# A change to a kernel

A Trainium2 kernel in Tile. Each change is traced through the code before it is run; then its result is given, and at the end why.

## The inputs

From the reference program:

~~~python
D_MODEL = 1024
BATCH = 1
SEQ = 512
DEPTH = 2
N_MEM = 256
HEAD_DIM = 64
MIX_WIDTH = D_MODEL
MEM_HEADS = 4
MEM_WIDTH = MEM_HEADS * HEAD_DIM
MAIN_WIDTH = MIX_WIDTH - MEM_WIDTH
SB_HEADS = MAIN_WIDTH // HEAD_DIM
CONV_WIDTH = 3
D_FF = -(-8 * D_MODEL // (3 * 256)) * 256
N_A_LAYERS = DEPTH // 2
N_B_LAYERS = DEPTH - N_A_LAYERS
BLOCK_Q = 128
EPS = 1e-6
kernel_name = "shortconv_stickbreaking_yoco_hybrid"
_drawn_inputs = setup_inputs
def setup_inputs(seed: int = 0) -> dict:
    key = jax.random.key(seed)
    ks = jax.random.split(key, 16)
    f32 = jnp.float32
    def nrm(k, shape, fan_in):
        return jax.random.normal(k, shape, f32) * (fan_in ** -0.5)
    def gain(k, shape):
        return jnp.ones(shape, f32) + 0.02 * jax.random.normal(k, shape, f32)
    x = jax.random.normal(ks[0], (BATCH, SEQ, D_MODEL), f32)
    mem = jax.random.normal(ks[1], (BATCH, N_MEM, D_MODEL), f32)
    return {
        "x": x,
        "mem": mem,
        "mix_norm": gain(ks[2], (DEPTH, D_MODEL)),
        "a_in": nrm(ks[3], (N_A_LAYERS, D_MODEL, 3 * MAIN_WIDTH + MEM_WIDTH), D_MODEL),
        "conv_w": nrm(ks[4], (N_A_LAYERS, CONV_WIDTH, MAIN_WIDTH), CONV_WIDTH),
        "b_in": nrm(ks[5], (N_B_LAYERS, D_MODEL, MAIN_WIDTH + MEM_WIDTH), D_MODEL),
        "kv_norm": gain(ks[6], (D_MODEL,)),
        "w_kv_shared": nrm(ks[7], (D_MODEL, 2 * MAIN_WIDTH), D_MODEL),
        "w_mem_kv": nrm(ks[8], (DEPTH, D_MODEL, 2 * MEM_WIDTH), D_MODEL),
        "w_o": nrm(ks[9], (DEPTH, MIX_WIDTH, D_MODEL), MIX_WIDTH),
        "ffn_norm": gain(ks[10], (DEPTH, D_MODEL)),
        "w_gate": nrm(ks[11], (DEPTH, D_MODEL, D_FF), D_MODEL),
        "w_up": nrm(ks[12], (DEPTH, D_MODEL, D_FF), D_MODEL),
        "w_down": nrm(ks[13], (DEPTH, D_FF, D_MODEL), D_FF),
        "mem_norm": gain(ks[14], (D_MODEL,)),
        "final_norm": gain(ks[15], (D_MODEL,)),
    }
def setup_inputs(seed=0):
    import zlib
    import numpy as np
    out = dict(_drawn_inputs(seed))
    spreads = {}
    factors = {'kv_norm': 19.279, 'ffn_norm': 3.429, 'mem_norm': 8.0, 'final_norm': 8.218}
    for name, (base, spread) in spreads.items():
        noise = np.random.default_rng([zlib.crc32(name.encode()), seed]).standard_normal(out[name].shape)
        drawn = base * np.exp(spread * noise) if base else spread * noise
        out[name] = __import__('jax').numpy.asarray(drawn.astype(out[name].dtype))
    for name, factor in factors.items():
        out[name] = (out[name] * factor).astype(out[name].dtype)
    return out
~~~

## The kernel

This version passes the check below. Parts that the changes do not touch are left out, as marked.

~~~python
import heapq
from contextlib import ExitStack
import concourse.bass as bass
import concourse.tile as tile
from concourse import mybir
from concourse.masks import make_identity
from concourse._compat import with_exitstack
F32 = mybir.dt.float32
F32R = mybir.dt.float32r
BF16 = mybir.dt.bfloat16
AF = mybir.ActivationFunctionType
ALU = mybir.AluOpType
AX = mybir.AxisListType
P = 128
D = 1024
S = 512
NT = S // P
KT = D // P
M = 256
NM = M // P
HD = 64
MAIN = 768
MEMW = 256
PAIRS = MAIN // P
CONV = 3
EPS = 1e-6
SCALE = 0.125
HI, LO = 0, 1
A_BUFS = 25
W_BUFS = 9
RAW_BUFS = 2
T_BUFS = 9
BIG_BUFS = 2
FF_GROUPS = ((0, 4), (4, 8), (8, 11))
SEVEN = FF_GROUPS[:2]
TAIL = 3
WARM = 14, 28
STICK_PACE = 4900
MEM_PACE = 12000, 10000
TURN_PACE = 600
LAG_OUT = 8000
LAG_OUT_LATE = 6000
LAG_DOWN = 8000
LAG_MEM = 6000
LAG_NEXT = 3000
LAG_SECOND = 3000
TURN_AFTER = 2
SUM_AFTER = 5
class Lanes:
    def __init__(self):
        self.now = 0
        self.heap = []
        self.n = 0
        self.live = set()
    def spawn(self, gen, after=0):
        self.n += 1
        self.live.add(gen)
        heapq.heappush(self.heap, (self.now + after, self.n, gen))
        return gen
    def step(self, gen):
        try:
            return next(gen)
        except StopIteration:
            self.live.discard(gen)
            return None
    def pump(self):
        while self.heap and self.heap[0][0] <= self.now:
            due, n, gen = heapq.heappop(self.heap)
            wait = self.step(gen)
            if wait is not None:
                heapq.heappush(self.heap, (max(due + wait, self.now - 2000), n, gen))
    def finish(self, *gens):
        for gen in gens:
            while gen in self.live:
                self.step(gen)
        self.heap = [e for e in self.heap if e[2] in self.live]
        heapq.heapify(self.heap)
    def until(self, gen, ready):
        while not ready():
            assert gen in self.live
            self.step(gen)
@with_exitstack
def trunk(ctx: ExitStack, tc: tile.TileContext, x, mem, mix_norm, a_in, conv_w, b_in,
          kv_norm, w_kv_shared, w_mem_kv, w_o, ffn_norm, w_gate, w_up, w_down,
          mem_norm, final_norm, out):
    nc = tc.nc
    lanes = Lanes()
    const = ctx.enter_context(tc.tile_pool(name="const", bufs=1))
    wpool = ctx.enter_context(tc.tile_pool(name="wpool", bufs=2))
    apool = ctx.enter_context(tc.tile_pool(name="apool", bufs=A_BUFS))
    tpool = ctx.enter_context(tc.tile_pool(name="tpool", bufs=T_BUFS))
    small = ctx.enter_context(tc.tile_pool(name="small", bufs=8))
    ps = ctx.enter_context(tc.tile_pool(name="ps", bufs=4, space=bass.MemoryType.PSUM))
    def slot(shape, dtype, name):
        return apool.tile(shape, dtype, tag="a", name=name)
    def t2(shape, dtype, name):
        return tpool.tile(shape, dtype, tag="t2", name=name)
    def acc(name):
        return ps.tile([P, 512], F32, tag="acc", name=name, bufs=4)
    def att(name):
        return ps.tile([P, 512], F32, tag="att", name=name, bufs=4)
    def mm(dst, a, b, start, stop):
        nc.tensor.matmul(dst, a, b, start=start, stop=stop)
        n = 1
        for d in dst.shape[1:]:
            n *= d
        lanes.now += n
    def transpose(dst, src, idn):
        keep(nc.tensor.transpose(dst, src, idn))
        lanes.now += P
    ordered = [True]
    def keep(ins):
        if ordered[0]:
            tc.keep_in_program_order(ins)
    def hi_of(dst, src):
        keep(nc.scalar.activation(dst, src, AF.Copy))
    def lo_of(dst, src, hi):
        keep(nc.vector.tensor_tensor(dst, src, hi.bitcast(F32), ALU.subtract))
    nw = [0]
    def raw_tile(shape):
        nw[0] += 1
        return wpool.tile(shape, F32, tag="raw", name=f"raw{nw[0]}", bufs=RAW_BUFS)
    def big_tile(shape, dtype, name):
        return wpool.tile(shape, dtype, tag="big", name=name, bufs=BIG_BUFS)
    def split(raw, nk, n):
        nw[0] += 1
        h = wpool.tile([P, nk, n], F32R, tag="w", name=f"wh{nw[0]}", bufs=W_BUFS)
        l = wpool.tile([P, nk, n], F32R, tag="w", name=f"wl{nw[0]}", bufs=W_BUFS)
        hi_of(h, raw)
        lo_of(l, raw, h)
        return h, l
    def load_cols(w, c0, parts=1):
        raw = raw_tile([P, KT, 256])
        n = 256 // parts
        for i in range(parts):
            nc.sync.dma_start(raw[:, :, i * n:(i + 1) * n],
                              w[:, c0 + i * n:c0 + (i + 1) * n].rearrange("(k p) c -> p k c", p=P))
        return raw
    def cols(w, c0, raw=None):
        raw = load_cols(w, c0) if raw is None else raw
        return [lambda h=h: split(raw[:, :, h * P:(h + 1) * P], KT, P) for h in range(2)]
    def rows(w, pieces, c0, n):
        for i in range(0, len(pieces), 2):
            two = pieces[i:i + 2]
# ... lines 145 to 155 left out
    xt = [const.tile([P, D], F32, name=f"x{t}") for t in range(NT)]
    def load_x(t):
        nc.sync.dma_start(xt[t], x[0, t * P:(t + 1) * P, :])
    ident = const.tile([P, P], F32, name="ident")
    make_identity(nc, ident)
    minus_half = const.tile([P, 1], F32, name="minus_half")
    nc.gpsimd.memset(minus_half, -0.5)
    m_rows = const.tile([16, P], F32, name="m_rows")
# ... lines 164 to 170 left out
    NP = 50
    p_rows = const.tile([NP, P], F32, name="p_rows")
# ... lines 173 to 177 left out
    def warm_up(n):
        for i in range(n):
            transpose(warm[:, i % 4 * P:(i % 4 + 1) * P], ident, ident)
    def columns(src, n, name):
        b = att(f"tr_{name}")
        transpose(b[:, :n], src, ident[:n, :n])
        c = const.tile([P, n], F32, name=name)
        keep(nc.vector.tensor_copy(c, b[:, :n]))
        return c
# ... lines 187 to 190 left out
    def load_table(func, after):
        nc.scalar.activation(small.tile([P, 1], F32, tag="table", name=f"table_{func}"), after, func)
    def sum_tile(name):
        return small.tile([P, 2], F32, tag="ss", name=f"ss_{name}")
    def square_sum(ss, xrow, hf, name, dve=False):
        row = xrow[:, hf * 512:(hf + 1) * 512]
        junk = tpool.tile([P, 512], BF16, tag="junk", name=f"junk_{name}{hf}", bufs=2)
        if dve:
            keep(nc.vector.scalar_tensor_tensor(junk, row, 1.0 / D, row, ALU.mult, ALU.mult,
                                                accum_out=ss[:, hf:hf + 1]))
        else:
            keep(nc.scalar.activation(junk, row, AF.Square, scale=1.0 / 32.0, accum_out=ss[:, hf:hf + 1]))
    def rstd_of(ss, name):
        m = small.tile([P, 1], F32, tag="ms", name=f"ms_{name}")
        keep(nc.vector.tensor_scalar(m, ss[:, 0:1], ss[:, 1:2], EPS, ALU.add, ALU.add))
        r = small.tile([P, 1], F32, tag="rstd", name=f"rstd_{name}")
        nc.gpsimd.tensor_tensor(r, m, minus_half, ALU.pow)
        return r
    class Feat:
        def __init__(self, name, width):
            self.per = 1024 // width
            self.name = name
            self.t = [[slot([P, self.per, width], F32R, f"{name}{hl}{g}")
                       for g in range(KT // self.per)] for hl in "hl"]
        def at(self, kt, hl, lo, hi):
            return self.t[hl][kt // self.per][:, kt % self.per, lo:hi]
    class Normed:
        def __init__(self, into, lag, paired=False):
            self.into, self.lag, self.paired = into, lag, paired
            self.name = into[0][0].name
            self.xn = {}
            self.chains = []
        def add(self, t, src, r):
            xn = slot([P, D], F32, f"xn_{self.name}{t}")
            keep(nc.vector.tensor_scalar(xn[:, 0:512], src[:, 0:512], r, None, ALU.mult))
            keep(nc.scalar.activation(xn[:, 512:D], src[:, 512:D], AF.Copy, scale=r))
            self.xn[t] = xn
            if t % 2:
                after = self.lag + (LAG_SECOND if t > 1 else 0)
                self.chains.append([lanes.spawn(g, after + i * LAG_NEXT)
                                    for i, g in enumerate(self.turn(t // 2))])
        def turn(self, tp):
            two = [self.xn.pop(2 * tp + u) for u in range(2)]
            banks = []
            def split(i, g):
                feat, gain = self.into[i]
                parts = []
                for j in range(2):
                    k = 2 * g + j
                    parts.append([feat.at(k, hl, tp * 256, (tp + 1) * 256) for hl in (HI, LO)]
                                 + [banks[g][:, j * 256:(j + 1) * 256], gain[:, k:k + 1]])
                for group in ([parts] if self.paired else [[p] for p in parts]):
                    for h, _, src, gc in group:
                        keep(nc.scalar.activation(h, src, AF.Copy, scale=gc))
                    for h, l, src, gc in group:
                        keep(nc.vector.scalar_tensor_tensor(l, src, gc, h.bitcast(F32), ALU.mult, ALU.subtract))
            def first():
                for g in range(KT // 2):
                    b = att(f"tr_{self.name}{tp}{g}")
                    banks.append(b)
                    for j in range(2):
                        for u in range(2):
                            transpose(b[:, (2 * j + u) * P:(2 * j + u + 1) * P],
                                      two[u][:, (2 * g + j) * P:(2 * g + j + 1) * P], ident)
                    split(0, g)
                    if g < KT // 2 - 1:
                        yield TURN_PACE
            def other(i):
                for g in range(KT // 2):
                    split(i, g)
                    yield TURN_PACE
            return [first()] + [other(i) for i in range(1, len(self.into))]
    def three(dst, a, b, first, last):
        mm(dst, a(HI), b(HI), first, False)
        mm(dst, a(HI), b(LO), False, False)
        mm(dst, a(LO), b(HI), False, last)
    def by_feature(dst, w, feat, lo, hi, steps=None):
        if steps is not None:
            for n, (k, a, b) in enumerate(steps):
                mm(dst, w[a][:, k, :], feat.at(k, b, lo, hi), n == 0, n == 3 * KT - 1)
            return
        for k in range(KT):
            three(dst, lambda hl: w[hl][:, k, :], lambda hl: feat.at(k, hl, lo, hi), k == 0, k == KT - 1)
            lanes.pump()
    def as_they_come(i):
        two = lambda g, a, b: [(k, a, b) for k in (2 * g, 2 * g + 1)]
        G = range(KT // 2)
        if i:
            return ([s for g in G for s in two(g, HI, HI) + two(g, HI, LO)] +
                    [s for g in G for s in two(g, LO, HI)])
        steps = []
        for g in range(KT // 2 + 1):
            steps += (two(g, HI, HI) + two(g, LO, HI) if g < KT // 2 else []) + (two(g - 1, HI, LO) if g else [])
        return steps
    class Opening:
        def __init__(self, make, first, second):
            self.make = make
            self.first, self.second = first, second
        def prepare(self):
            self.gets = self.first() + self.second()
            self.w = [get() for get in self.gets[:2]]
        def run(self, feat, chains, order=lambda i: None):
            banks = []
            for s0, s1, need in ((0, 256, chains[0]), (256, 512, chains[1])):
                lanes.finish(need[0])
                for i in range(4):
                    if i == len(self.w):
                        self.w.append(self.gets[i]())
                    if i == len(banks):
                        banks.append(self.make(i))
                    by_feature(banks[i][:, s0:s1], self.w[i], feat, s0, s1, order(i) if s0 == 0 else None)
            return banks
    def by_token(w, pieces, c0, n, lhs, ntok, name, done, tail=1):
        banks = [acc(f"{name}{t}") for t in range(ntok)]
        got = []
        nk = sum(len(p) for p in pieces)
        at = 0
        for i, (kts, wp) in enumerate(rows(w, pieces, c0, n)):
            got.append((at, kts, wp))
            at += len(kts)
            if i >= len(pieces) - tail and i != len(pieces) - 1:
                continue
            for t in range(ntok):
                for a, ks, (wh, wl) in got:
                    for j, k in enumerate(ks):
                        three(banks[t][:, :n], lambda hl: lhs(k, hl, t), lambda hl: (wh, wl)[hl][:, j, :],
                              a + j == 0, a + j == nk - 1)
                        lanes.pump()
                if i == len(pieces) - 1:
                    done(t, banks[t])
            got = []
    def normed(t, src, into, name, dve):
        ss = sum_tile(name)
        for hf in range(2):
            square_sum(ss, src, hf, name, dve[hf])
        into.add(t, src, rstd_of(ss, name))
# ... lines 327 to 330 left out
    for t in range(2):
        for hf in range(2):
            square_sum(ss01[t], xt[t], hf, f"x{t}", hf == 1)
        r01.append(rstd_of(ss01[t], f"x{t}"))
    for t in range(2):
        nx.add(t, xt[t], r01[t])
    first = Opening(lambda i: acc(f"pa{i}"), lambda: cols(a_in[0], 3 * MAIN, first_raw[0]),
                    lambda: cols(a_in[0], MAIN, first_raw[1]))
    first.gets = first.first() + first.second()
    first.w = [first.gets[0]()]
    lanes.finish(*nx.chains[0])
    first.w.append(first.gets[1]())
    ss23 = {t: sum_tile(f"x{t}") for t in range(2, NT)}
    for t in range(2, NT):
        for hf in range(2):
            square_sum(ss23[t], xt[t], hf, f"x{t}", hf == 1)
    for t in range(2, NT):
        r = rstd_of(ss23[t], f"x{t}")
        first.w.append(first.gets[t]())
        nx.add(t, xt[t], r)
    ordered[0] = False
    memt = [slot([P, D], F32, f"mem{m}") for m in range(NM)]
    for m in range(NM):
        nc.sync.dma_start(memt[m], mem[0, m * P:(m + 1) * P, :])
    p_cols = columns(p_rows, NP, "p_cols")
    g_ffn = [p_cols[:, 0:8], p_cols[:, 8:16]]
    g_kv, cw, g_mem = p_cols[:, 16:24], p_cols[:, 24:42], p_cols[:, 42:50]
    banks = first.run(hmix, nx.chains, as_they_come)
    memT = Feat("memT", M)
    nm = Normed([(memT, g_mem)], LAG_MEM)
    for m in range(NM):
        normed(m, memt[m], nm, f"m{m}", (False, False))
    def queries(b, name):
        q = slot([P, 2, S], F32R, name)
        for hh in range(2):
            r = hh * HD
            own, other = slice(r, r + HD), slice(HD - r, P - r)
            nc.scalar.activation(q[own, hh, :], b[own, :], AF.Copy, scale=SCALE)
            nc.vector.scalar_tensor_tensor(q[other, hh, :], b[own, :], SCALE, q[own, hh, :].bitcast(F32),
                                           ALU.mult, ALU.subtract)
        return q
    def keys(b, kd, kl):
        for hh in range(2):
            r = hh * HD
            own, other = slice(r, r + HD), slice(HD - r, P - r)
            hi_of(kd[own, hh, :], b[own, :])
            hi_of(kd[other, hh, :], b[own, :])
            lo_of(kl[own, hh, :], b[own, :], kd[own, hh, :])
    def scores_of(dst, q, hh, t, kd, kl):
        mm(dst, q[:, hh, t * P:(t + 1) * P], kd, True, False)
        mm(dst, q[:, hh, t * P:(t + 1) * P], kl, False, True)
    def zero_rows(kl):
        for hh in range(2):
            nc.gpsimd.memset(kl[HD - hh * HD:P - hh * HD, hh, :].bitcast(F32), 0.0)
    def mem_kv(layer):
        mk = []
        mv = slot([P, 2, 4, 2, HD], F32R, f"mv{layer}")
        w = w_mem_kv[layer]
        for c, get in enumerate(cols(w, 0)):
            b = acc(f"mk{layer}{c}")
            by_feature(b[:, :M], get(), memT, 0, M)
            k = slot([P, 4, M], F32R, f"mk{layer}{c}")
            zero_rows(k[:, 2:4, :])
            keys(b[:, :M], k[:, 0:2, :], k[:, 2:4, :])
            mk.append(k)
        def done(t, b):
            src = b[:, :MEMW].rearrange("p (h d) -> p h d", h=4)
            hi_of(mv[:, t, :, HI, :], src)
            lo_of(mv[:, t, :, LO, :], src, mv[:, t, :, HI, :])
        by_token(w, [[0, 1, 2, 3], [4, 5, 6, 7]], MEMW, MEMW,
                 lambda k, hl, t: memT.at(k, hl, t * P, (t + 1) * P), NM, f"mv{layer}", done)
        return mk, mv
    def stacked_pv(pv, r, yf, name):
        tmp = t2([P, S], F32, f"pv_{name}")
        nc.scalar.activation(tmp[r:r + HD, :], pv[HD:P, :], AF.Copy)
        nc.vector.tensor_tensor(yf[r:r + HD, :], pv[0:HD, :], tmp[r:r + HD, :], ALU.add)
    def split_y(yf, name):
        y = slot([P, 2, S], F32R, name)
        hi_of(y[:, HI, :], yf)
        lo_of(y[:, LO, :], yf, y[:, HI, :])
        return y
    def mem_attention(qs, layer, ys, pace):
        mk, mv = mkv[layer]
        prob, pT, yfs = {}, {}, {}
        def scores(head, tp):
            pair, nm = head // 2, f"{layer}{head}{tp}"
            sc = att(f"sc{nm}")
            for u in range(2):
                t = 2 * tp + u
# ... lines 420 to 422 left out
            mx = small.tile([P, 2], F32, tag="mx", name=f"mx{nm}")
            nc.vector.tensor_reduce(mx, sc3, axis=AX.X, op=ALU.max, negate=True)
            pr = t2([P, 2, M], F32, f"pr{nm}")
            sm = small.tile([P, 2], F32, tag="sm", name=f"sm{nm}")
            for u in range(2):
                nc.scalar.activation(pr[:, u, :], sc3[:, u, :], AF.Exp, bias=mx[:, u:u + 1],
                                     accum_out=sm[:, u:u + 1])
            rs = small.tile([P, 2], F32, tag="rs", name=f"rs{nm}")
            nc.vector.reciprocal(rs, sm)
            for u in range(2):
                nc.vector.tensor_scalar(pr[:, u, :], pr[:, u, :], rs[:, u:u + 1], None, ALU.mult)
            prob[head, tp] = pr
            if (head, tp) == (3, 1):
# ... lines 436 to 478 left out
    for cc in range(3):
# ... lines 480 to 492 left out
        for c, get in enumerate(cols(a_in[0], 2 * MAIN + cc * 256)):
# ... lines 494 to 501 left out
            for k in range(1, CONV):
                nc.vector.scalar_tensor_tensor(cv, cu[:, k:k + S], cw[:, 6 * k + f:6 * k + f + 1], cv,
                                               ALU.mult, ALU.add)
        for c, get in enumerate(cols(a_in[0], cc * 256)):
            f = 2 * cc + c
            b = acc(f"bg{f}")
            by_feature(b, get(), hmix, 0, S)
            nc.vector.tensor_tensor(cg[c], b, cg[c], ALU.mult)
            ymain[f] = split_y(cg[c], f"ya{f}")
        if cc == 0:
            lanes.finish(*nm.chains[0])
            mkv.append(mem_kv(0))
            mat = lanes.spawn(mem_attention(qma, 0, ym, MEM_PACE[0]))
        if cc == 1:
            mkv.append(mem_kv(1))
    lanes.finish(mat)
    def residual(t, hf, b, ss, name):
        part = xt[t][:, hf * 512:(hf + 1) * 512]
        nc.vector.tensor_tensor(part, b, part, ALU.add)
        if ss is not None:
            square_sum(ss[t], xt[t], hf, f"{name}{t}")
    def sums(name):
        return [sum_tile(f"{name}{t}") for t in range(NT)]
    def ylhs(ys):
        return lambda k, hl, t: ys(k)[:, hl, t * P:(t + 1) * P]
    def out_proj(layer, ys, then):
        ss = sums(f"sso{layer}")
        for hf in range(2):
            def done(t, b):
                residual(t, hf, b, ss, f"o{layer}")
                if hf == 1:
                    then(t, rstd_of(ss[t], f"o{layer}{t}"))
            by_token(w_o[layer], [[6, 7], [0, 1], [2, 3], [4, 5]], hf * 512, 512, ylhs(ys), NT,
                     f"o{layer}{hf}", done, tail=TAIL if hf else 1)
    def out_proj_late(layer, ys, last, opening, then):
        for hf in range(2):
            by_token(w_o[layer], [[6, 7], [0, 1], [2, 3]], hf * 512, 512, ylhs(ys), NT,
                     f"o{layer}{hf}", lambda t, b: residual(t, hf, b, None, f"oa{layer}"))
        wp = [list(rows(w_o[layer], [[4, 5]], hf * 512, 512))[0][1] for hf in range(2)]
        last()
        opening.prepare()
        ss = sums(f"sso{layer}")
        for t in range(NT):
            for hf in range(2):
                b = acc(f"ol{layer}{t}{hf}")
                for j, k in enumerate((4, 5)):
                    three(b, lambda hl: ylhs(ys)(k, hl, t), lambda hl: wp[hf][hl][:, j, :], j == 0, j == 1)
                    lanes.pump()
                residual(t, hf, b, ss, f"ob{layer}")
            then(t, rstd_of(ss[t], f"o{layer}{t}"))
    def ffn_opening(layer):
        held = {}
        def first():
            held["g"], held["u"] = cols(w_gate[layer], 0), cols(w_up[layer], 0)
            return [held["g"][0], held["u"][0]]
        return Opening(lambda i: att(f"gu{layer}{i}"), first, lambda: [held["g"][1], held["u"][1]])
    def seven_lhs(even, odd, name):
        h0, h1 = slice(0, 256), slice(256, 512)
        sub = lambda dst, a, b: nc.vector.tensor_tensor(dst, a, b, ALU.subtract)
        diff = t2([P, S], F32, f"ns_{name}")
        n4 = t2([P, 256], F32, f"n4_{name}")
        sub(diff[:, h0], even[:, h1], odd[:, h1])
        sub(diff[:, h1], even[:, h0], even[:, h1])
        sub(even[:, h1], even[:, h0], diff[:, h0])
        sub(n4, odd[:, h0], even[:, h1])
        o, e, d = (split_y(v, f"{name}{n}") for v, n in ((odd, "o"), (even, "e"), (diff, "d")))
        n = slot([P, 2, 256], F32R, f"{name}n")
        hi_of(n[:, HI, :], n4)
        lo_of(n[:, LO, :], n4, n[:, HI, :])
        home = {"A11": (e, 0), "A12": (o, 0), "A22": (o, 1), "N1": (d, 0), "S3": (d, 1), "S2": (e, 1),
                "N4": (n, 0)}
        def at(operand, hl, t):
            y, hf = home[operand]
            return y[:, hl, hf * 256 + t * P:hf * 256 + (t + 1) * P]
        return at
    def seven_products(w, g0, lhs, name):
        n = len(lhs)
        rows4 = w[2 * g0 * P:2 * (g0 + n) * P, :].rearrange("(c two p) n -> p c two n", two=2, p=P)
        def block(i, j):
            return rows4[:, :, i, j * 512:(j + 1) * 512]
        def load(raw, first, second=None):
            tc.keep_in_program_order(nc.sync.dma_start(raw, block(*first)))
            if second is not None:
                tc.keep_in_program_order(nc.gpsimd.dma_start(raw, block(*second), accum_op=ALU.add))
            return raw
        def product(make, operand, raw):
            banks = [make(f"{operand}_{name}{t}") for t in range(2)]
            for c in range(0, n, 2):
                wp = split(raw[:, c:c + 2, :], 2, 512)
                for j in range(2):
                    for t in range(2):
                        three(banks[t], lambda hl: lhs[c + j](operand, hl, t), lambda hl: wp[hl][:, j, :],
                              c + j == 0, c + j == n - 1)
                        lanes.pump()
            return banks
        def copies(banks):
            held = [t2([P, S], F32, f"v_{name}{t}") for t in range(2)]
            for t in range(2):
                nc.scalar.activation(held[t], banks[t], AF.Copy)
            return held
        def plus(dst, raw):
            for c in range(0, n, 2):
                nc.vector.tensor_tensor(dst[:, c:c + 2, :], dst[:, c:c + 2, :], raw[:, c:c + 2, :], ALU.add)
        def onto(t, hf, v, op=ALU.add):
            part = xt[t][:, hf * 512:(hf + 1) * 512]
            nc.vector.tensor_tensor(part, part, v, op)
        shape = [P, n, 512]
        r1 = load(big_tile(shape, F32, f"b11_{name}"), (0, 0))
        r2 = load(big_tile(shape, F32, f"t1_{name}"), (0, 0), (0, 1))
        r3 = load(raw_tile(shape), (0, 1), (1, 1))
        v = copies(product(acc, "A11", r1))
        for t in range(2):
            onto(t, 0, v[t])
        u = copies(product(acc, "N1", r2))
        b3 = product(att, "S3", r3)
        plus(r1, r3)
        b2 = product(att, "S2", r1)
        w = [t2([P, S], F32, f"w_{name}{t}") for t in range(2)]
        for t in range(2):
            nc.vector.tensor_tensor(v[t], b2[t], v[t], ALU.subtract)
            nc.vector.tensor_tensor(w[t], b3[t], v[t], ALU.subtract)
        r4 = load(big_tile(shape, F32, f"b21_{name}"), (1, 0))
        b = product(acc, "A12", r4)
        for t in range(2):
            onto(t, 0, b[t])
        r5 = load(raw_tile(shape), (1, 1))
        plus(r1, r4)
        b = product(acc, "N4", r5)
        for t in range(2):
            onto(t, 1, b[t])
        b = product(att, "A22", r1)
        for t in range(2):
            onto(2 + t, 0, b[t])
        left = []
        for t in range(2):
            left += [lambda t=t: onto(t, 1, v[t])]
        for t in range(2):
            left += [lambda t=t: onto(t, 1, u[t]), lambda t=t: onto(2 + t, 1, u[t])]
        for t in range(2):
            left += [lambda t=t: onto(2 + t, 0, w[t]), lambda t=t: onto(2 + t, 1, w[t], ALU.subtract)]
        return left
    def ffn(layer, h, chains, opening, then, half=lambda t, hf: None):
        ss = sums(f"ssf{layer}")
        pending = []
        for g0, g1 in FF_GROUPS:
            hid = {}
            seven = (g0, g1) in SEVEN
            for c in range(g0, g1):
                if c == 0:
                    banks = opening.run(h, chains)
                else:
                    gg = cols(w_gate[layer], c * 256)
                    uu = cols(w_up[layer], c * 256)
                for i in range(2):
                    f = 2 * c + i
                    if c == 0:
                        bg, bu = banks[2 * i:2 * i + 2]
                    else:
                        bg, bu = att(f"g{layer}{f}"), att(f"u{layer}{f}")
                        wg, wu = gg[i](), uu[i]()
                        by_feature(bg, wg, h, 0, S)
                        by_feature(bu, wu, h, 0, S)
                    sg = t2([P, S], F32, f"sg{layer}{f}")
                    nc.scalar.activation(sg, bg, AF.Silu)
                    nc.vector.tensor_tensor(sg, sg, bu, ALU.mult)
                    for add in pending[:3]:
                        add()
                    del pending[:3]
                    if not seven:
                        hid[f] = split_y(sg, f"hid{layer}{f}")
                    elif i == 0:
                        even = sg
                    else:
                        hid[c] = seven_lhs(even, sg, f"hid{layer}{c}")
            if seven:
                pending += seven_products(w_down[layer], g0, [hid[c] for c in range(g0, g1)], f"d{layer}{g0}")
                continue
            last = g1 == 11
            for hf in range(2):
                def done(t, b):
                    residual(t, hf, b, ss if last else None, f"f{layer}{g0}")
                    if last:
                        half(t, hf)
                    if last and hf == 1:
                        then(t, rstd_of(ss[t], f"f{layer}{t}"))
                by_token(w_down[layer], [[2 * c, 2 * c + 1] for c in range(g0, g1)], hf * 512, 512,
                         ylhs(lambda k: hid[k]), NT, f"d{layer}{g0}{hf}", done, tail=TAIL if last and hf else 1)
    def ys(k):
        return ymain[k] if k < PAIRS else ym[k - PAIRS]
    h = Feat("hffn0", S)
    nh = Normed([(h, g_ffn[0])], LAG_OUT)
    opening = ffn_opening(0)
    def to_ffn(t, r):
        nh.add(t, xt[t], r)
        if t == 1:
            opening.prepare()
    out_proj(0, ys, to_ffn)
    hq = Feat("hmix1", S)
    hkv = Feat("hkv", S)
    nq = Normed([(hq, g_mix[1]), (hkv, g_kv)], LAG_DOWN)
    def both_norms(t, r):
        nq.add(t, xt[t], r)
        if t == 1:
            first.prepare()
    first = Opening(lambda i: acc(f"pb{i}"), lambda: cols(b_in[0], MAIN), lambda: cols(b_in[0], 0))
    ffn(0, h, nh.chains, opening, both_norms)
    key_lo = []
    for i in range(BIG_BUFS):
        two = big_tile([P, 2, 2, S], F32R, f"kl{i}")
        key_lo += [two[:, j] for j in range(2)]
    for kl in key_lo:
        zero_rows(kl)
    qs = [None] * PAIRS
    ks = [None] * PAIRS
    vs = {}
    ymain = [None] * PAIRS
    ym = []
    def values(g4):
        def done(t, b):
            if t % 2 == 0:
                vs[g4, t // 2] = slot([P, 2, 4, 2, HD], F32R, f"v{g4}{t}")
            dst = vs[g4, t // 2][:, t % 2]
            src = b[:, :256].rearrange("p (h d) -> p h d", d=HD)
            hi_of(dst[:, :, HI, :], src)
            lo_of(dst[:, :, LO, :], src, dst[:, :, HI, :])
        by_token(w_kv_shared, [[0, 1, 2, 3], [4, 5, 6, 7]], MAIN + g4 * 256, 256,
                 lambda k, hl, t: hkv.at(k, hl, t * P, (t + 1) * P), NT, f"v{g4}", done)
    def value(t, head, both):
        v = vs[head // 4, t // 2][:, t % 2, head % 4]
        return v.rearrange("p a d -> p (a d)") if both else v[:, HI, :]
    def causal(block, fill):
        nc.gpsimd.affine_select(out=block, in_=block, pattern=[[-1, P]], compare_op=ALU.is_gt,
                                fill=fill, base=0, channel_multiplier=1)
    def stick(pace):
        weight, aT, pvs, yfs = {}, {}, {}, {}
        def weigh(p, hh, i):
            q, (kd, kl) = qs[p], ks[p]
            n, nm = (i + 1) * P, f"{p}{hh}{i}"
            z = att(f"z{nm}")[:, :n]
            scores_of(z, q, hh, i, kd[:, hh, :n], kl[:, hh, :n])
            sn = t2([P, S], F32, f"sn{nm}")
            sp = t2([P, S], F32, f"sp{nm}")
            nc.scalar.activation(sn[:, :n], z, AF.Sigmoid, scale=-1.0)
            causal(sn[:, i * P:n], 1.0)
            nc.scalar.activation(sp[:, :n], z, AF.Sigmoid)
            causal(sp[:, i * P:n], 0.0)
            back = sn[:, 1:n][:, ::-1]
            nc.vector.tensor_tensor_scan(back, back, back, 1.0, ALU.mult, ALU.bypass)
            nc.vector.tensor_tensor(sp[:, :n - 1], sp[:, :n - 1], sn[:, 1:n], ALU.mult)
            weight[p, hh, i] = sp
            if (p, hh, i) == (PAIRS - 1, 1, NT - 1):
                load_table(AF.Silu, sp[:, n - 1:n])
        def turn(p, hh, i):
            n, u, nm = (i + 1) * P, i % 2, f"{p}{hh}{i}"
            if u == 0:
                aT[p, hh, i // 2] = [slot([P, 4, 256], F32R, f"aT{hl}{nm}") for hl in "hl"]
            sp = weight.pop((p, hh, i))
            b = att(f"at{nm}")
            for j in range(i + 1):
                transpose(b[:, j * P:(j + 1) * P], sp[:, j * P:(j + 1) * P], ident)
            src = b[:, :n].rearrange("p (j c) -> p j c", j=i + 1)
            dst = [a[:, 0:i + 1, u * P:(u + 1) * P] for a in aT[p, hh, i // 2]]
            hi_of(dst[HI], src)
            lo_of(dst[LO], src, dst[HI])
        def weighted(p, hh, ip):
# ... lines 767 to 777 left out
            if ip == 1:
                stacked_pv(pvs.pop(head), r, yfs[p], f"s{head}")
                if hh == 1:
                    ymain[p] = split_y(yfs.pop(p), f"ys{p}")
        steps = [(p, hh, i) for p in range(PAIRS) for hh in range(2) for i in range(NT)]
        N = len(steps)
        for n in range(N + SUM_AFTER):
            if n < N:
                while ks[steps[n][0]] is None:
                    yield 1000
                weigh(*steps[n])
            if 0 <= n - TURN_AFTER < N:
                turn(*steps[n - TURN_AFTER])
            if 0 <= n - SUM_AFTER < N and steps[n - SUM_AFTER][2] % 2:
                p, hh, i = steps[n - SUM_AFTER]
                weighted(p, hh, i // 2)
            yield int(pace * (steps[min(n, N - 1)][2] + 1) / 2.5)
    banks = first.run(hq, nq.chains)
    for chain in nq.chains:
        lanes.finish(*chain)
    mat = lanes.spawn(mem_attention([queries(banks[c], f"qm_b{c}") for c in range(2)], 1, ym, MEM_PACE[1]))
    for p in range(2):
        qs[p] = queries(banks[2 + p], f"q{p}")
    for c2 in range(1, 3):
        for c, get in enumerate(cols(b_in[0], c2 * 256)):
            b = acc(f"q{c2}{c}")
            by_feature(b, get(), hq, 0, S)
            qs[2 * c2 + c] = queries(b, f"q{2 * c2 + c}")
    for c2 in range(3):
        values(c2)
        if c2 == 0:
            lanes.finish(mat)
        for c, get in enumerate(cols(w_kv_shared, c2 * 256)):
            b = acc(f"k{c2}{c}")
            by_feature(b, get(), hkv, 0, S)
            p = 2 * c2 + c
            kd = slot([P, 2, S], F32R, f"kd{p}")
            kl = key_lo[p % len(key_lo)]
            keys(b, kd, kl)
            ks[p] = kd, kl
            if p == 1:
                sticks = lanes.spawn(stick(STICK_PACE))
    def ys_late(k):
        if k < PAIRS:
            lanes.until(sticks, lambda: ymain[k] is not None)
        return ys(k)
    h = Feat("hffn1", S)
    nh = Normed([(h, g_ffn[1])], LAG_OUT_LATE)
    opening = ffn_opening(1)
    out_proj_late(1, ys_late, lambda: lanes.finish(sticks), opening,
                  lambda t, r: nh.add(t, xt[t], r))
    g_final = slot([P, D], F32, "g_final")
    nc.sync.dma_start(g_final, final_norm.partition_broadcast(P))
    xg = {}
    def gained(t, hf):
        if hf == 0:
            xg[t] = slot([P, D], F32, f"out{t}")
        c = slice(hf * 512, (hf + 1) * 512)
        nc.vector.tensor_tensor(xg[t][:, c], xt[t][:, c], g_final[:, c], ALU.mult)
    def finish(t, r):
        o = xg[t]
        nc.vector.tensor_scalar(o[:, 512:D], o[:, 512:D], r, None, ALU.mult)
        nc.scalar.activation(o[:, 0:512], o[:, 0:512], AF.Copy, scale=r)
        for c in (slice(512, D), slice(0, 512)):
            nc.sync.dma_start(out[0, t * P:(t + 1) * P, c], o[:, c])
    ffn(1, h, nh.chains, opening, finish, gained)
_INS = ["x", "mem", "mix_norm", "a_in", "conv_w", "b_in", "kv_norm", "w_kv_shared", "w_mem_kv",
        "w_o", "ffn_norm", "w_gate", "w_up", "w_down", "mem_norm", "final_norm"]
def kernel(**inputs):
    import numpy as _np
    import concourse.bacc as _bacc
    import concourse.tile as _tile
    from concourse import mybir as _mybir
    from concourse.bass_utils import run_bass_kernel_spmd as _run
    nc = _bacc.Bacc("TRN2", target_bir_lowering=False, num_devices=1)
    arrays, args = {}, []
    for name in _INS:
        a = _np.ascontiguousarray(inputs[name])
        arrays[f"in_{name}_dram"] = a
        args.append(nc.dram_tensor(f"in_{name}_dram", a.shape, _mybir.dt.from_np(a.dtype),
                                   kind="ExternalInput").ap())
    args.append(nc.dram_tensor("out_0_dram", (1, S, D), F32, kind="ExternalOutput").ap())
    with _tile.TileContext(nc) as tc:
        trunk(tc, *args)
    r = _run(nc, [arrays], core_ids=[0])
    return r.results[0]["out_0_dram"]
~~~

## The check

Each version is built for the chip and then run in the instruction-level simulator with its race detector on. The run must end, and the outputs must be finite and agree with the reference within bounds. A version can fail by a data race, a semaphore race, a deadlock, NaN or inf, wrong values, a read of memory that it has not written, or a refusal by the build. The simulator fills memory that was never written with NaN and refuses most reads of bytes that still belong to an earlier tile. Tile gives a tile its slot at its first write; tiles of one tag take their slots in the order in which the code first writes them, while other ready work may be reordered; a deadlock over slots is found when the kernel is built.

## Change 1, to the kernel above

~~~diff
--- before.py
+++ after.py
@@ -32,7 +32,6 @@
 T_BUFS = 9
 BIG_BUFS = 2
 FF_GROUPS = ((0, 4), (4, 8), (8, 11))
-SEVEN = FF_GROUPS[:2]
 TAIL = 3
 WARM = 14, 28
 STICK_PACE = 4900
@@ -379,9 +378,11 @@
     def scores_of(dst, q, hh, t, kd, kl):
         mm(dst, q[:, hh, t * P:(t + 1) * P], kd, True, False)
         mm(dst, q[:, hh, t * P:(t + 1) * P], kl, False, True)
-    def zero_rows(kl):
+    def zero_rows(kl, late=False):
         for hh in range(2):
-            nc.gpsimd.memset(kl[HD - hh * HD:P - hh * HD, hh, :].bitcast(F32), 0.0)
+            ins = nc.gpsimd.memset(kl[HD - hh * HD:P - hh * HD, hh, :].bitcast(F32), 0.0)
+            if late:
+                tc.keep_in_program_order(ins)
     def mem_kv(layer):
         mk = []
         mv = slot([P, 2, 4, 2, HD], F32R, f"mv{layer}")
@@ -555,8 +556,8 @@
             held["g"], held["u"] = cols(w_gate[layer], 0), cols(w_up[layer], 0)
             return [held["g"][0], held["u"][0]]
         return Opening(lambda i: att(f"gu{layer}{i}"), first, lambda: [held["g"][1], held["u"][1]])
-    def seven_lhs(even, odd, name):
-        h0, h1 = slice(0, 256), slice(256, 512)
+    def seven_lhs(even, odd, last, name):
+        h0, h1 = (slice(256 * (i ^ last), 256 * (i ^ last) + 256) for i in range(2))
         sub = lambda dst, a, b: nc.vector.tensor_tensor(dst, a, b, ALU.subtract)
         diff = t2([P, S], F32, f"ns_{name}")
         n4 = t2([P, 256], F32, f"n4_{name}")
@@ -572,47 +573,74 @@
                 "N4": (n, 0)}
         def at(operand, hl, t):
             y, hf = home[operand]
-            return y[:, hl, hf * 256 + t * P:hf * 256 + (t + 1) * P]
+            c = (h0, h1)[hf].start if y is not n else 0
+            return y[:, hl, c + t * P:c + (t + 1) * P]
         return at
-    def seven_products(w, g0, lhs, name):
-        n = len(lhs)
-        rows4 = w[2 * g0 * P:2 * (g0 + n) * P, :].rearrange("(c two p) n -> p c two n", two=2, p=P)
-        def block(i, j):
-            return rows4[:, :, i, j * 512:(j + 1) * 512]
-        def load(raw, first, second=None):
-            tc.keep_in_program_order(nc.sync.dma_start(raw, block(*first)))
-            if second is not None:
-                tc.keep_in_program_order(nc.gpsimd.dma_start(raw, block(*second), accum_op=ALU.add))
+    class Blocks:
+        def __init__(self, w, g0, lhs, name):
+            self.lhs, self.name, self.n = lhs, name, len(lhs)
+            self.rows4 = w[2 * g0 * P:2 * (g0 + self.n) * P, :].rearrange("(c two p) n -> p c two n", two=2, p=P)
+            self.shape = [P, self.n, 512]
+        def load(self, raw, first, *more):
+            tc.keep_in_program_order(nc.sync.dma_start(raw, self.block(*first)))
+            for of in more:
+                self.more(raw, of)
             return raw
-        def product(make, operand, raw):
-            banks = [make(f"{operand}_{name}{t}") for t in range(2)]
+        def more(self, raw, of):
+            tc.keep_in_program_order(nc.gpsimd.dma_start(raw, self.block(*of), accum_op=ALU.add))
+        def block(self, i, j):
+            return self.rows4[:, :, i, j * 512:(j + 1) * 512]
+        def product(self, make, operand, raw, by_tile=None):
+            banks = []
+            n = self.n
+            def piece(c, wp, t):
+                for j in range(min(2, n - c)):
+                    three(banks[t], lambda hl: self.lhs[c + j](operand, hl, t), lambda hl: wp[hl][:, j, :],
+                          c + j == 0, c + j == n - 1)
+                    lanes.pump()
+            def halves(c):
+                return split(raw[:, c:min(c + 2, n), :], min(2, n - c), 512)
+            def bank(t):
+                banks.append(make(f"{operand}_{self.name}{t}"))
+            if by_tile is not None:
+                wps = [(c, halves(c)) for c in range(0, n, 2)]
+                for t in range(2):
+                    bank(t)
+                    for c, wp in wps:
+                        piece(c, wp, t)
+                    by_tile(t, banks[t])
+                return
+            for t in range(2):
+                bank(t)
             for c in range(0, n, 2):
-                wp = split(raw[:, c:c + 2, :], 2, 512)
-                for j in range(2):
-                    for t in range(2):
-                        three(banks[t], lambda hl: lhs[c + j](operand, hl, t), lambda hl: wp[hl][:, j, :],
-                              c + j == 0, c + j == n - 1)
-                        lanes.pump()
+                wp = halves(c)
+                for t in range(2):
+                    piece(c, wp, t)
             return banks
-        def copies(banks):
-            held = [t2([P, S], F32, f"v_{name}{t}") for t in range(2)]
+        def copies(self, banks, what):
+            held = [t2([P, S], F32, f"{what}_{self.name}{t}") for t in range(2)]
             for t in range(2):
                 nc.scalar.activation(held[t], banks[t], AF.Copy)
             return held
-        def plus(dst, raw):
-            for c in range(0, n, 2):
-                nc.vector.tensor_tensor(dst[:, c:c + 2, :], dst[:, c:c + 2, :], raw[:, c:c + 2, :], ALU.add)
-        def onto(t, hf, v, op=ALU.add):
-            part = xt[t][:, hf * 512:(hf + 1) * 512]
-            nc.vector.tensor_tensor(part, part, v, op)
-        shape = [P, n, 512]
+    def plus(dst, raw):
+        for c in range(0, dst.shape[1], 2):
+            nc.vector.tensor_tensor(dst[:, c:c + 2, :], dst[:, c:c + 2, :], raw[:, c:c + 2, :], ALU.add)
+    def x_part(t, hf):
+        return xt[t][:, hf * 512:(hf + 1) * 512]
+    def onto(t, hf, v, op=ALU.add):
+        nc.vector.tensor_tensor(x_part(t, hf), x_part(t, hf), v, op)
+    def dma_onto(t, hf, v):
+        tc.keep_in_program_order(nc.gpsimd.dma_start(x_part(t, hf), v, accum_op=ALU.add))
+    def seven_products(w, g0, lhs, name):
+        s = Blocks(w, g0, lhs, name)
+        load, product, shape = s.load, s.product, s.shape
         r1 = load(big_tile(shape, F32, f"b11_{name}"), (0, 0))
         r2 = load(big_tile(shape, F32, f"t1_{name}"), (0, 0), (0, 1))
         r3 = load(raw_tile(shape), (0, 1), (1, 1))
-        v = copies(product(acc, "A11", r1))
+        v = s.copies(product(acc, "A11", r1), "v")
         for t in range(2):
             onto(t, 0, v[t])
-        u = copies(product(acc, "N1", r2))
+        u = s.copies(product(acc, "N1", r2), "u")
         b3 = product(att, "S3", r3)
         plus(r1, r3)
         b2 = product(att, "S2", r1)
@@ -640,12 +668,58 @@
         for t in range(2):
             left += [lambda t=t: onto(2 + t, 0, w[t]), lambda t=t: onto(2 + t, 1, w[t], ALU.subtract)]
         return left
+    def last_products(w, g0, lhs, name, ss, half, then):
+        s = Blocks(w, g0, lhs, name)
+        load, product, shape = s.load, s.product, s.shape
+        def finished(t, hf):
+            square_sum(ss[t], xt[t], hf, f"{name}{t}")
+            half(t, hf)
+            if hf == 1:
+                then(t, rstd_of(ss[t], f"{name}{t}"))
+        r1 = load(big_tile(shape, F32, f"t2_{name}"), (0, 0), (0, 1), (1, 1))
+        r2 = load(big_tile(shape, F32, f"t3_{name}"), (0, 1), (1, 1))
+        r3 = load(raw_tile(shape), (0, 0))
+        r4 = load(raw_tile(shape), (1, 0))
+        v = s.copies(product(acc, "S2", r1), "v")
+        s.more(r1, (1, 0))
+        b3 = product(att, "S3", r2)
+        load(r2, (0, 0), (0, 1))
+        b = product(acc, "A11", r3)
+        r5 = load(raw_tile(shape), (1, 1))
+        w = [t2([P, S], F32, f"w_{name}{t}") for t in range(2)]
+        for t in range(2):
+            nc.vector.tensor_tensor(v[t], v[t], b[t], ALU.subtract)
+            nc.vector.tensor_tensor(w[t], b3[t], v[t], ALU.subtract)
+            dma_onto(t, 0, w[t])
+            dma_onto(2 + t, 1, v[t])
+        for t in range(2):
+            onto(2 + t, 0, b[t])
+        for t in range(2):
+            onto(t, 1, w[t], ALU.subtract)
+        def c21(t, b):
+            onto(t, 0, b)
+            finished(t, 0)
+        def c22(t, b):
+            u = t2([P, S], F32, f"u_{name}{t}")
+            onto(t, 1, b)
+            finished(t, 1)
+            nc.scalar.activation(u, b, AF.Copy)
+            dma_onto(2 + t, 1, u)
+        def c1(hf):
+            def done(t, b):
+                onto(2 + t, hf, b)
+                finished(2 + t, hf)
+            return done
+        product(att, "A22", r1, c21)
+        product(acc, "N1", r2, c22)
+        product(att, "A12", r4, c1(0))
+        product(acc, "N4", r5, c1(1))
     def ffn(layer, h, chains, opening, then, half=lambda t, hf: None):
         ss = sums(f"ssf{layer}")
         pending = []
         for g0, g1 in FF_GROUPS:
             hid = {}
-            seven = (g0, g1) in SEVEN
+            last = g1 == FF_GROUPS[-1][1]
             for c in range(g0, g1):
                 if c == 0:
                     banks = opening.run(h, chains)
@@ -667,25 +741,15 @@
                     for add in pending[:3]:
                         add()
                     del pending[:3]
-                    if not seven:
-                        hid[f] = split_y(sg, f"hid{layer}{f}")
-                    elif i == 0:
+                    if i == 0:
                         even = sg
                     else:
-                        hid[c] = seven_lhs(even, sg, f"hid{layer}{c}")
-            if seven:
-                pending += seven_products(w_down[layer], g0, [hid[c] for c in range(g0, g1)], f"d{layer}{g0}")
-                continue
-            last = g1 == 11
-            for hf in range(2):
-                def done(t, b):
-                    residual(t, hf, b, ss if last else None, f"f{layer}{g0}")
-                    if last:
-                        half(t, hf)
-                    if last and hf == 1:
-                        then(t, rstd_of(ss[t], f"f{layer}{t}"))
-                by_token(w_down[layer], [[2 * c, 2 * c + 1] for c in range(g0, g1)], hf * 512, 512,
-                         ylhs(lambda k: hid[k]), NT, f"d{layer}{g0}{hf}", done, tail=TAIL if last and hf else 1)
+                        hid[c] = seven_lhs(even, sg, last, f"hid{layer}{c}")
+            lhs = [hid[c] for c in range(g0, g1)]
+            if not last:
+                pending += seven_products(w_down[layer], g0, lhs, f"d{layer}{g0}")
+            else:
+                last_products(w_down[layer], g0, lhs, f"d{layer}{g0}", ss, half, then)
     def ys(k):
         return ymain[k] if k < PAIRS else ym[k - PAIRS]
     h = Feat("hffn0", S)
@@ -710,7 +774,7 @@
         two = big_tile([P, 2, 2, S], F32R, f"kl{i}")
         key_lo += [two[:, j] for j in range(2)]
     for kl in key_lo:
-        zero_rows(kl)
+        zero_rows(kl, True)
     qs = [None] * PAIRS
     ks = [None] * PAIRS
     vs = {}
@@ -830,7 +894,7 @@
     nc.sync.dma_start(g_final, final_norm.partition_broadcast(P))
     xg = {}
     def gained(t, hf):
-        if hf == 0:
+        if t not in xg:
             xg[t] = slot([P, D], F32, f"out{t}")
         c = slice(hf * 512, (hf + 1) * 512)
         nc.vector.tensor_tensor(xg[t][:, c], xt[t][:, c], g_final[:, c], ALU.mult)
~~~

### Trace

1. The diff, hunk by hunk.
 - `SEVEN` is removed.
 - `zero_rows` gains `late`, which keeps the GpSimd memsets in program order.
 - `seven_lhs` gains `last`, which swaps the token halves `h0`/`h1`; `at` reads each operand's start column.
 - `Blocks` replaces the local helpers: DMA loads with accumulation, `product` with an odd `n` and an optional `by_tile` callback (tags "w", "acc", "att").
 - `plus`, `onto`, `x_part` move out; `dma_onto` accumulates by DMA into `xt`. `seven_products` uses them.
 - `last_products` is new: two "big" tiles, three "raw" tiles, t2 tiles v, w, u, and callbacks into `half`/`then`.
 - `ffn` sends the third group (c = 8, 9, 10) through it.
 - `key_lo` zeroing passes `True`; `gained` allocates `xg[t]` on first use.

2. Does `seven_lhs` keep its columns straight? With `last` true, h0 = 256:512 and h1 = 0:256. `diff[:, h0]` holds N1 = A21-A22, `diff[:, h1]` holds S3 = A11-A21, `even[:, h1]` becomes S2 = A11-A21+A22, and n4 = A12-S2. For S3, hf = 1, so c = 0 and t = 1 reads columns 128:256, where S3 lies. `n` is 256 wide and gets c = 0. The lookup agrees with the writes.

3. Is the algebra of `last_products` right? Row 1 is now tiles 2 and 3, row 2 tiles 0 and 1. r1 = B11+B12+B22, r2 = B12+B22, r3 = B11, r4 = B21, r5 = B22.
 - v = S2·T2 - A11·B11 and w = S3·T3 - v.
 - Tile t, half 0, gets w + A22(T2+B21). S2·T2 = S3·T2 + A22·T2, so this reduces to A21·B11 + A22·B21.
 - Tile t, half 1, gets N1(B11+B12) - w, which is A21·B12 + A22·B22.
 - Tile 2+t, half 0, gets A11·B11 + A12·B21.
 - Tile 2+t, half 1, gets v + u + N4·B22 = A11·B12 + A12·B22.
 
 All four blocks are complete before their `finished`: for example u and v are issued before `c1(1)`.

4. Odd n = 3. `halves(0)` splits two blocks and `halves(2)` one, shape [P, 1, 512]. `piece(2, …)` runs j = 0 only, so c+j = 2 = n-1 stops the accumulation. Each bank is 512 fp32 = 2 KiB, and its group opens with `start` at c+j = 0. In the `by_tile` form, one bank's whole group runs before the next bank is made. Nothing is left open.

5. Are the accumulating DMAs legal and ordered? They are fp32 to fp32, issued from `nc.gpsimd`, with SBUF or DRAM sources. The Trainium skill's DMA page ties accumulation to GpSimd and warns that another access to the same bytes must wait for the earlier DMA's semaphore. Here `dma_onto(t, 0, w[t])` and the later `onto(t, 0, b)` name the same `xt[t]` region, and dependencies on tile accesses supply the waits. `s.more(r1, (1, 0))` follows the S2 splits that read r1, and `load(r2, …)` follows the S3 splits; both are tracked on the same tile.

6. Pending additions. Group 2 leaves 2+4+4 = 10 closures. Group 3 makes 3·2 = 6 visits of up to three, so all ten are issued before `last_products`.

7. Slots of tag "raw" (`RAW_BUFS = 2`). In `last_products` of layer 0, r3 and r4 take the two slots. The A11 splits consume r3, and r5 is loaded into its place. From then on the occupants are r4 (read only by `product(att, "A12", r4, c1(0))`) and r5 (read only by the N4 product). Does anything ask for a raw slot before A12 reads r4?

8. The callback of `product(acc, "N1", r2, c22)` answers this. For t = 1, `c22` calls `finished(1, 1)`, where hf == 1, so it calls `then(1, …)`. In `ffn(0, …, both_norms)`, that runs `if t == 1: first.prepare()`. `prepare` evaluates `self.first() + self.second()`, which is `cols(b_in[0], MAIN)` and `cols(b_in[0], 0)`. `cols` calls `load_cols` at once, so two further raw tiles, call them q1 and q2, are written by DMA. Then `[get() for get in self.gets[:2]]` splits both halves of q1 into four tiles of tag "w".

9. Can those four be written? Their first writer is `hi_of(h, raw)` on q1, which needs q1's DMA, which needs a raw slot. r5 precedes q1 in tag order, so r4 and r5 hold both slots. r4 is freed only after its splits in A12, which write new "w" tiles. Those come after the four q1 tiles in the code, and tiles of one tag are first written in code order. So: q1's w tiles wait for q1, q1 waits for r4 (or r5), r4 waits for A12's w tiles, and A12's w tiles wait for q1's w tiles. r5 gives no other way out, since N4's w tiles come later still.

10. Could reordering open the cycle? `ordered[0]` is False here, so other ready work may move, but the order within tag "w" stays. Nine "w" buffers do not help, because the missing slot is a raw one. Could A12 have split before the callback? `wps` is built inside each `product` call, and the A12 call stands after the N1 call returns. The cycle stands.

11. Why did the old tail not meet it? `by_token` called `done` only at i == len(pieces)-1, after the last piece was taken from `rows`; with `tail=TAIL` for hf = 1, all three pieces were taken before any token ran. The inside of `rows` is partly left out, but the new cycle does not use it: every line in it is printed.

12. Remaining places. Layer 1 uses `finish`, which prepares nothing, so it has no such cycle. "big" tiles r1, r2 are two for two slots, and the late `key_lo` tiles wait for them. For "a", group 3 holds 12 operand tiles against 16 in the earlier groups. `gained` makes each `xg[t]` at half 0 first, as every `finished(·, 0)` precedes `finished(·, 1)`.

13. Weighing. The arithmetic, banks and DMA orders close. The raw/w slot cycle in layer 0's last group depends on no timing and is met while the kernel is scheduled, before any simulation. The forecast is a deadlock over slots, found at build.

Verdict before the run: it deadlocks (chance of passing: 5 in 100).

### Result

The version deadlocked.

~~~text
DeadlockException: Deadlock detected!
Tile raw166_4488 (needed by I-4489, InstDMACopy from kernel.py::135) is waiting for a slot of tag 'raw' of pool 'wpool' (bufs=2); all of that tag's slots are held by raw154_4293, raw161_4386.
If the tiles on a line above must be live at the same time, raise bufs= for their tag or give some of them another tag.
  line 924, in kernel: with _tile.TileContext(nc) as tc:
~~~

## Trying a fix

Steps 7 to 9 found this. By the `nw` count, holders `raw154_4293` and `raw161_4386` are r4 and r5; `raw166_4488`, loaded by `load_cols`, is q1. `first.prepare()` must follow the N4 splits in code; `then(2, …)` is the first call that does.

~~~diff
--- before.py
+++ after.py
@@ -766,5 +766,5 @@
     def both_norms(t, r):
         nq.add(t, xt[t], r)
-        if t == 1:
+        if t == 2:
             first.prepare()
     first = Opening(lambda i: acc(f"pb{i}"), lambda: cols(b_in[0], MAIN), lambda: cols(b_in[0], 0))
~~~

At `then(2, …)` inside `c1(1)`, the A12 and N4 splits already stand in the code, so r4 and r5 can be released before q1 and q2 need slots. N4 holds four "w" tiles for its second token tile and `prepare` adds four, eight of nine. The remaining risk is a fault so far hidden in the accumulating DMAs, or "a" slots: hq, hkv, xn and the operands share 25. By count they drain in order, so a pass is likely. Chance of passing: 85 in 100.

The patched version passed the check.

The pass confirms the cycle is gone; the patched version was not run on a chip. The patch cures the fault: `first.prepare()` moves behind the A12 and N4 splits in the code, so the four "w" tiles of q1 no longer come before A12's. "must follow the N4 splits" is too strong: by slot count, following A12's splits suffices, since q1 then takes r4's slot and N4's splits do not wait for q2. A call between those products is another place, not run.

## Why change 1 failed

The rule is the check's: tiles of one tag are first written in code order. A callback must therefore not load into a full staging tag and split the load while the splits that would free a slot write tiles of the same tag as its own splits and come later in the code. The earlier kernel was safe because `done` ran after the last of `rows(...)`, so, as far as the printed part of `rows` shows, no loaded weights of that product were still waiting for their split.

On a chip. The build stops while the instructions are being ordered, so no program exists and nothing reaches a chip.

The trace in hindsight. Step 8 decided it by following `then(1, …)` into `first.prepare()`, and step 9 closed the cycle. Recounted: ten closures in step 6 and 12 against 16 operand tiles in step 12 hold. The message answers the question that ends step 7. Step 11 leans on `rows`, partly left out, but the cycle does not. The arithmetic of steps 2 and 3 never ran in the failing version; the patched version keeps it unchanged, and its outputs agreed with the reference.

To carry over. When a callback inside a product can load and split further weights, list which tiles of the same staging tag are loaded but not yet read at that call. Check that enough of their readers' output tiles come before the callback's in the tag order to free the slot it needs.
